# A change to a kernel

A Trainium2 kernel in raw Bass. Each change is traced through the code before it is run; then its result is given, and at the end why.

## The inputs

From the reference program:

~~~python
D_MODEL = 1024
BATCH = 1
SEQ = 256
DEPTH = 1
CHUNK = 64
N_META = 16
Q_BLOCK = 128
ROPE_THETA = 10000.0
NORM_EPS = 1e-6
NEG_INF = -1e30
FOX_HEADS = 8
FOX_HEAD_DIM = 64
DSA_HEADS = 8
Q_RANK = 256
KV_RANK = 128
QK_NOPE_DIM = 64
QK_ROPE_DIM = 32
V_HEAD_DIM = 64
IDX_HEADS = 4
IDX_HEAD_DIM = 64
IDX_ROPE_DIM = 32
IDX_TOPK_MAX = 256
N_EXPERTS = 32
TOP_K = 4
D_EXPERT = D_MODEL
SWIGLU_ALPHA = 1.702
SWIGLU_LIMIT = 7.0
EXPERT_BLOCK = 128
FOX_WIDTH = FOX_HEADS * FOX_HEAD_DIM
DSA_WIDTH = DSA_HEADS * V_HEAD_DIM
IN_SPLITS = (FOX_WIDTH, FOX_WIDTH, FOX_WIDTH, FOX_HEADS, Q_RANK, KV_RANK, QK_ROPE_DIM, IDX_HEAD_DIM, IDX_HEADS, D_MODEL, D_MODEL)
D_IN = sum(IN_SPLITS)
kernel_name = 'hybrid_fox_dsa_moe_meta_layer'
_drawn_inputs = setup_inputs
def setup_inputs(seed: int = 0) -> dict:
    key = jax.random.key(seed)
    ks = jax.random.split(key, 24)
    f32 = jnp.float32
    L = DEPTH
    def nrm(k, shape, scale):
        return jax.random.normal(k, shape, f32) * scale
    def gain(k, shape):
        return 1.0 + 0.02 * jax.random.normal(k, shape, f32)
    return {
        'x': nrm(ks[0], (BATCH, SEQ, D_MODEL), 1.0),
        'meta_tokens': nrm(ks[1], (N_META, D_MODEL), 1.0),
        'norm_mix_g': gain(ks[2], (L, D_MODEL)),
        'w_in': nrm(ks[3], (L, D_MODEL, D_IN), D_MODEL ** -0.5),
        'b_forget': nrm(ks[4], (L, FOX_HEADS), 0.1),
        'q_norm_g': gain(ks[5], (L, Q_RANK)),
        'w_uq': nrm(ks[6], (L, Q_RANK, DSA_HEADS * (QK_NOPE_DIM + QK_ROPE_DIM)), Q_RANK ** -0.5),
        'kv_norm_g': gain(ks[7], (L, KV_RANK)),
        'w_uk': nrm(ks[8], (L, DSA_HEADS, QK_NOPE_DIM, KV_RANK), KV_RANK ** -0.5),
        'w_uv': nrm(ks[9], (L, DSA_HEADS, KV_RANK, V_HEAD_DIM), KV_RANK ** -0.5),
        'w_qidx': nrm(ks[10], (L, Q_RANK, IDX_HEADS * IDX_HEAD_DIM), Q_RANK ** -0.5),
        'kidx_ln_g': gain(ks[11], (L, IDX_HEAD_DIM)),
        'kidx_ln_b': nrm(ks[12], (L, IDX_HEAD_DIM), 0.02),
        'w_branch_a': nrm(ks[13], (L, FOX_WIDTH, D_MODEL), FOX_WIDTH ** -0.5),
        'w_branch_b': nrm(ks[14], (L, DSA_WIDTH, D_MODEL), DSA_WIDTH ** -0.5),
        'w_out': nrm(ks[15], (L, D_MODEL, D_MODEL), D_MODEL ** -0.5),
        'norm_ffn_g': gain(ks[16], (L, D_MODEL)),
        'w_router': nrm(ks[17], (L, D_MODEL, N_EXPERTS), D_MODEL ** -0.5),
        'b_router': nrm(ks[18], (L, N_EXPERTS), 0.01),
        'w_gate_up': nrm(ks[19], (L, N_EXPERTS, D_MODEL, 2 * D_EXPERT), D_MODEL ** -0.5),
        'b_gate_up': nrm(ks[20], (L, N_EXPERTS, 2 * D_EXPERT), 0.01),
        'w_down': nrm(ks[21], (L, N_EXPERTS, D_EXPERT, D_MODEL), D_EXPERT ** -0.5),
        'b_down': nrm(ks[22], (L, N_EXPERTS, D_MODEL), 0.01),
        'norm_final_g': gain(ks[23], (D_MODEL,)),
    }
def setup_inputs(seed=0):
    import zlib
    import numpy as np
    out = dict(_drawn_inputs(seed))
    spreads = {}
    factors = {'kv_norm_g': 3.241, 'b_gate_up': 8.0, 'b_down': 8.0, 'norm_final_g': 2.904}
    for name, (base, spread) in spreads.items():
        noise = np.random.default_rng([zlib.crc32(name.encode()), seed]).standard_normal(out[name].shape)
        drawn = base * np.exp(spread * noise) if base else spread * noise
        out[name] = jnp.asarray(drawn.astype(out[name].dtype))
    for name, factor in factors.items():
        out[name] = (out[name] * factor).astype(out[name].dtype)
    return out
~~~

## The kernel

This version passes the check below. Parts that the changes do not touch are left out, as marked.

~~~python
import concourse.bass as bass
from concourse import mybir
from contextlib import ExitStack
P = 128
D = 1024
SEQ = 256
META = 16
KEYS = META + SEQ
CH = D // P
HEADS = 8
HD = 64
NOPE, ROPE = 64, 32
QK = NOPE + ROPE
QRANK, KVRANK = 256, 128
IH, ID = 4, 64
TOPK_SEL = 64
EXPERTS, TOPK = 32, 4
ARENA = 32352
CAP = 64
PAIRS = EXPERTS // 2
# ... lines 21 to 26 left out
MID = 8 + QRANK + KVRANK + ROPE + ID + IH
# ... lines 28 to 33 left out
K_ID, K_LT, K_ONE, K_FM, K_CM, K_IOTA, K_COS, K_SIN = 0, 128, 256, 384, 656, 928, 992, 1040
# ... lines 35 to 49 left out
UNROLL = 2
TURN_LOADS = 2 * UNROLL * EXPERT_LOADS
TURN_USES = TURN_LOADS // ESLOT
TURNS = PAIRS // UNROLL
KEPT_TURN = 5
# ... lines 55 to 65 left out
BIAS_TURN = KEPT_TURN + 1
# ... lines 67 to 105 left out
def build(nc, x, meta, w_in, b_forget, w_uq, w_uk, w_uv, w_qidx, kln_g, kln_b, w_a, w_b, w_out,
# ... lines 107 to 114 left out
    with ctx:
        def sb(name, cols, dt=f32):
            return ctx.enter_context(nc.sbuf_tensor(name, [P, cols], dt))
        def sem(name):
            return ctx.enter_context(nc.semaphore(name))
        ring = sb("ring", NSLOT * SLOT)
        kst = sb("kst", KCOLS)
        h1 = sb("h1", 2 * D)
# ... lines 123 to 127 left out
        st = sb("st", 64)
# ... lines 129 to 134 left out
        arena = sb("arena", ARENA)
# ... lines 136 to 205 left out
        braw = [hT[32 * n:32 * n + EXPERTS, D:2 * D] for n in (1, 2)]
# ... lines 207 to 214 left out
        pickg = take(4 * CAP).rearrange("p (e t j) -> p e t j", e=2, t=2)
        gz = take(2 * EXPERTS).rearrange("p (t e) -> p t e", t=2)
# ... lines 217 to 224 left out
        bdn = arena[0:EXPERTS, kept_at[at_merged]:kept_at[at_merged] + D]
        pickgT = wr[:]
        glu_end, pickgT_end = squares[:, 0:512], squares[:, 512:512 + 2 * P]
        gT = kst[0:EXPERTS, K_LT:K_LT + 2 * P]
        yr = kst[:, K_FM:K_FM + 512]
# ... lines 230 to 233 left out
        ident = kst[:, K_ID:K_ID + P]
# ... lines 235 to 238 left out
        iota = kst[:, K_IOTA:K_IOTA + CAP]
        thr = kst[:, K_THR:K_THR + SEQ // CAP]
        cos = kst[:, K_COS:K_COS + 48].rearrange("p (t n) -> p t n", t=3)
        sin = kst[:, K_SIN:K_SIN + 48].rearrange("p (t n) -> p t n", t=3)
        psum = ctx.enter_context(nc.psum_tensor("psum", [P, 8 * 512], f32))
        bank = [psum[:, n * 512:(n + 1) * 512] for n in range(8)]
        def banks(a, b):
            return psum[:, a * 512:b * 512]
# ... lines 247 to 270 left out
        filled = [sem(f"bank{n}_filled") for n in range(ROT)]
        emptied = [sem(f"bank{n}_emptied") for n in range(ROT)]
# ... lines 273 to 305 left out
        s_three = sem("third_quarter_of_projection_done")
        s_half = sem("first_half_of_projection_done")
        s_rt = sem("router_products_ready")
        s_rank = sem("ranks_counted")
        s_rkt = sem("rank_table_ready")
        s_rmx = sem("router_maximum_ready")
        s_rex = sem("router_exp_ready")
        s_mask = sem("router_mask_ready")
        s_np = sem("pass_count_ready")
# ... lines 315 to 322 stand in the diff
        s_pick = sem("pick_ready")
        s_pkg = sem("gated_picks_ready")
        s_gath = sem("pair_gathered")
        s_xg0 = sem("first_quarter_of_first_gather_in_sbuf")
        s_xg = sem("gathered_in_sbuf")
        s_pgf = sem("gated_pick_transposed")
        s_pgt = sem("gated_pick_in_sbuf")
        s_glu = sem("glu_clamped")
        s_lin = sem("features_of_odd_expert_out_of_psum")
# ... lines 332 to 335 left out
        s_sc = sem("rows_scattered")
        s_acc = [sem(f"rows_of_tile{t}_added") for t in range(2)]
# ... lines 338 to 348 left out
        s_moe = sem("vector_expert_step")
        block = ctx.enter_context(nc.Block())
        def job_bank(name):
            return bank[JOB[name] % ROT]
# ... lines 353 to 356 left out
        def fill_end(last, name):
            last.then_inc(filled[JOB[name] % ROT], 1)
        def wait_filled(eng, name):
            eng.wait_ge(filled[JOB[name] % ROT], JOB[name] // ROT + 1)
        def empty_end(last, name):
            last.then_inc(emptied[JOB[name] % ROT], 1)
# ... lines 363 to 390 left out
        def _(sp):
            sp.dma_start(h1[:, 0:D], x[0, 0:P, :]).then_inc(s_x[0], 16)
            sp.dma_start(kst[:, 0:P], consts[:, 0:P]).then_inc(s_idn, 16)
            first = slot(0)[:, 0:CH * (MID // 2)].rearrange("p (c n) -> p c n", c=CH)
            half = CH // 2
            sp.dma_start(first[:, 0:half, :], w_in_v[:, 0:half, C_MID:C_MID + MID // 2]).then_inc(s_first, 16)
            sp.dma_start(h1[:, D:2 * D], x[0, P:2 * P, :]).then_inc(s_x[1], 16)
            sp.dma_start(first[:, half:CH, :], w_in_v[:, half:CH, C_MID:C_MID + MID // 2]).then_inc(slot_loaded[0], 16)
# ... lines 399 to 449 left out
            def last_loads(base):
                for idx in range(REFILL_END + LOAD_TURNS * TURN_LOADS, PASS_LOADS):
# ... lines 452 to 454 left out
                    rows = rows_of(idx - GU_LOADS, 1) if left else down_rows(EXPERTS - 1)
# ... lines 456 to 475 left out
            def whole_pass(b):
# ... lines 477 to 483 left out
                for idx in range(REFILL_END + kept_turn * TURN_LOADS, REFILL_END + (kept_turn + 1) * TURN_LOADS):
# ... lines 485 to 490 left out
                    if idx == KEPT_LOAD[0] + ESLOT:
                        sp.dma_start(bdn, b_dn[0]).then_inc(s_bdn, 16)
# ... lines 493 to 522 left out
            ahead = last_slot_ahead()
# ... lines 524 to 583 left out
        def _(sc):
# ... lines 585 to 589 left out
            for t, (rows, _) in enumerate(TILES):
                sc.wait_ge(s_x[t], 16)
                src = h1[:, t * D:(t + 1) * D] if t < 2 else xs[0:META, 2 * D:3 * D]
# ... lines 593 to 595 left out
            def copy_out(name, dst, src):
                wait_filled(sc, name)
                empty_end(sc.activation(dst, src, ACT.Copy), name)
            def strips_out(name, dst, width):
                wait_filled(sc, name)
                for j in range(4):
                    ins = sc.activation(dst[0:META, 2, j * width:(j + 1) * width],
                                        job_bank(name)[32 * j:32 * j + META, 0:width], ACT.Copy)
                empty_end(ins, name)
            for t in range(2):
                sc.wait_ge(s_xri, t + 1)
                wait_filled(sc, ("mid", t))
                empty_end(sc.activation(mid[:, t, :], job_bank(("mid", t))[:, 0:MID], ACT.Copy,
# ... lines 609 to 630 left out
            def two_heads_out(name, dst, k, width):
                wait_filled(sc, name)
                sc.activation(dst[0:64, 2 * k, :], job_bank(name)[0:64, 0:width], ACT.Copy)
                empty_end(sc.activation(dst[0:64, 2 * k + 1, :], job_bank(name)[64:128, 0:width], ACT.Copy), name)
# ... lines 635 to 675 left out
            def output_tile(n):
                sc.wait_ge(s_pv, 2 * n + 2)
                dst = (oaT if n < 2 else obT)[:, 2 * (n % 2):2 * (n % 2) + 2, :]
                sc.activation(dst, bank[6 + n % 2].rearrange("p (c k) -> p c k", c=2), ACT.Copy).then_inc(s_on, 1)
# ... lines 680 to 696 left out
            for t in range(2):
                for n in range(2):
                    wait_emptied(sc, ("out", t, n))
                sc.activation(hs[:, t, :], h1[:, t * D:(t + 1) * D], ACT.Square,
# ... lines 701 to 704 left out
                sc.activation(hs[:, t, :].rearrange("q (b j p) -> q b j p", p=P, j=GU_ROWS),
                              h1[:, t * D:(t + 1) * D].rearrange("q (b p j) -> q b j p", p=P, j=GU_ROWS),
                              ACT.Copy, scale=st[:, 22 + t:23 + t]).then_inc(s_hs, 1)
# ... lines 708 to 712 left out
            n_pass = sc.value_load(npi[0:1, 0:1], min_val=1, max_val=SEQ // CAP)
            def rows_out(tb, o, home, read=None):
                slot_done(sc, tb, o)
                if read is not None:
                    sc.wait_ge(s_act, read)
                sc.activation(gl.rearrange("q (b j p) -> q b j p", p=P, j=DN_ROWS),
                              banks(home, home + 2).rearrange("q (b p j) -> q b j p", p=P, j=DN_ROWS),
                              ACT.Copy).then_inc(s_gl, 1)
            def sigmoid(x, src=glu):
                sc.wait_ge(s_glu, x + 1)
                sc.activation(sg, src, ACT.Sigmoid, scale=1.702).then_inc(s_sig, 1)
            def pick_out(x, home, dst=pickgT):
                sc.wait_ge(s_pgf, x + 1)
                sc.activation(dst[0:CAP, :], bank[home][0:CAP, 0:2 * P], ACT.Copy)
                sc.activation(dst[CAP:2 * CAP, :], bank[home][0:CAP, 0:2 * P], ACT.Copy).then_inc(s_pgt, 1)
# ... lines 728 to 734 stand in the diff
                pick_out(a, 7)
                if last:
                    pick_out(a + 1, 6, pickgT_end)
                    sigmoid(a + 1, glu_end)
                    down_out(tb, o + 2, 1)
                    down_out(tb, o + 3, 0)
# ... lines 741 to 746 stand in the diff
                sigmoid(a + 2)
            with sc.Fori(0, n_pass) as b:
                sc.wait_ge(s_low, b * PAIRS + 1)
                for n in range(2):
                    sc.dma_start(braw[n], b_gu[0, :, n * D:(n + 1) * D]).then_inc(s_bias, 16)
                rows_out(sc.snap(b * TURNS), -1, 6)
                sc.wait_ge(s_btf, b + 1)
                sc.activation(biasT[:].rearrange("p (h n) -> p h n", h=2),
# ... lines 755 to 766 stand in the diff
                        expert_pair(tb, u, False)
                tb = sc.snap(b * TURNS + (TURNS - 1))
                expert_pair(tb, 0, False)
                expert_pair(tb, 1, True)
            sc.activation(st[:, 60:61], st[:, 61:62], ACT.Sqrt)
            for t in range(2):
                sc.wait_ge(s_acc[t], n_pass * EXPERTS)
                sc.activation(spare, h1[:, t * D:(t + 1) * D], ACT.Square,
                              accum_out=st[:, 28 + t:29 + t]).then_inc(s_fss, 1)
# ... lines 776 to 780 left out
            for n, col in enumerate(OUT_COLS):
                sc.activation(fin[:, 1, col], fin[:, 1, col], ACT.Copy, scale=st[:, 31:32]).then_inc(s_fin1, 1)
# ... lines 783 to 785 left out
        def _(dve):
# ... lines 787 to 792 left out
            def scaled(dst, src, vec, cols):
                return v.tensor_tensor(dst, src, vec.unsqueeze(2).broadcast_to([P] + cols), ALU.mult)
            def rope4(dst1, dst2, x1, x2, c, s, tmp):
                a, b_, c_, d_ = tmp
                v.tensor_tensor(a, x1, c, ALU.mult)
                v.tensor_tensor(b_, x2, s, ALU.mult)
                v.tensor_tensor(c_, x1, s, ALU.mult)
                link(v.tensor_tensor(d_, x2, c, ALU.mult))
                v.tensor_tensor(dst1, a, b_, ALU.subtract)
                return v.tensor_tensor(dst2, c_, d_, ALU.add)
            def input_scale(t):
                rows = TILES[t][0]
                dve.wait_ge(s_ss, t + 1)
                v.tensor_scalar(st[:, 3 + t:4 + t], st[:, t:t + 1], 1.0 / D, EPS, ALU.mult, ALU.add).then_inc(s_ms, 1)
# ... lines 807 to 813 left out
                v.tensor_scalar(meta_rows, meta_rows, st[0:rows, 3 + t:4 + t], None, ALU.mult).then_inc(s_xs, 1)
# ... lines 815 to 824 left out
            def scaled_features(t):
# ... lines 826 to 828 left out
                v.tensor_tensor(xnT[:, :, col:col + rows], xr[:, :, t * P:(t + 1) * P],
                                bank[7 - t][:, 0:P].unsqueeze(1).broadcast_to([P, CH, P]), ALU.mult).then_inc(s_xn, 1)
# ... lines 831 to 846 left out
            v.tensor_tensor(z, mid[:, :, M_F:M_F + HEADS], bfor[:].unsqueeze(1).broadcast_to([P, 3, HEADS]),
                            ALU.add).then_inc(s_fz, 1)
# ... lines 849 to 853 left out
            link(v.tensor_reduce(st[:, 32:35], ki, AX.X, ALU.add))
            link(v.tensor_scalar(st[:, 32:35], st[:, 32:35], 1.0 / ID, None, ALU.mult))
            link(v.tensor_tensor(kc, ki, st[:, 32:35].unsqueeze(2).broadcast_to([P, 3, ID]), ALU.subtract))
            sqv = sq[:, 0:3 * ID].rearrange("p (t n) -> p t n", t=3)
            link(v.tensor_tensor(sqv, kc, kc, ALU.mult))
            link(v.tensor_reduce(st[:, 13:16], sqv, AX.X, ALU.add))
            dve.wait_ge(s_mss, 5)
            v.tensor_scalar(st[:, 8:10], st[:, 8:10], 1.0 / QRANK, EPS, ALU.mult, ALU.add)
            v.tensor_scalar(st[:, 10:13], st[:, 10:13], 1.0 / KVRANK, EPS, ALU.mult, ALU.add)
            v.tensor_scalar(st[:, 13:16], st[:, 13:16], 1.0 / ID, EPS, ALU.mult, ALU.add).then_inc(s_mms, 1)
# ... lines 864 to 868 left out
            for t in range(2):
                ins = v.tensor_scalar(mid[:, t, M_CQ:M_CQ + QRANK], mid[:, t, M_CQ:M_CQ + QRANK],
                                      st[:, 8 + t:9 + t], None, ALU.mult)
            ins.then_inc(s_cqn, 1)
            for t in range(3):
                ins = v.tensor_scalar(mid[:, t, M_CKV:M_CKV + KVRANK], mid[:, t, M_CKV:M_CKV + KVRANK],
                                      st[:, 10 + t:11 + t], None, ALU.mult)
            ins.then_inc(s_ckn, 1)
            link(v.tensor_tensor(kc, kc, st[:, 13:16].unsqueeze(2).broadcast_to([P, 3, ID]), ALU.mult))
            link(v.tensor_tensor(kc, kc, klng[:].unsqueeze(1).broadcast_to([P, 3, ID]), ALU.mult))
            link(v.tensor_tensor(kc, kc, klnb[:].unsqueeze(1).broadcast_to([P, 3, ID]), ALU.add))
# ... lines 880 to 882 left out
            v.tensor_tensor(lte, ltri, ident, ALU.add).then_inc(s_lte, 1)
            tmp3 = [rt[:, 48 * n:48 * n + 48].rearrange("p (t n) -> p t n", t=3) for n in range(8)]
            for n, o in enumerate((0, ID)):
                last = rope4(kk[:, :, o:o + 16], kk[:, :, o + 16:o + 32], kk[:, :, o:o + 16],
                             kk[:, :, o + 16:o + 32], cos, sin, tmp3[4 * n:4 * n + 4])
            last.then_inc(s_kk, 1)
# ... lines 889 to 892 left out
            empty_end(v.tensor_scalar(ckvT, job_bank(("ckvT", 0))[:, 0:KEYS], vT[:, V_KV:V_KV + 1], None,
                                      ALU.mult), ("ckvT", 0))
# ... lines 895 to 901 left out
            empty_end(v.tensor_scalar(nF[0:HEADS, :], job_bank("FT")[0:HEADS, 0:KEYS], -(HD ** 0.5), None,
                                      ALU.mult), "FT")
# ... lines 904 to 916 left out
            for t in range(2):
                w = WIDTH[t]
                for h in range(IH):
# ... lines 920 to 922 left out
                    ins = v.scalar_tensor_tensor(isc[:, t, 0:w], rel[:, n % 3, 0:w],
                                                 mid[:, t, M_IW + h:M_IW + h + 1], base, ALU.mult, ALU.add)
# ... lines 925 to 930 left out
                v.tensor_scalar(selb[:, t, 0:w], wrk[:, t, 0:w], TAKEN / 2, NEG, ALU.is_gt,
                                ALU.mult).then_inc(s_sel, 1)
            dve.wait_ge(s_sel, 2)
            for i in range(len(ITEMS) + 2):
                if i < len(ITEMS):
# ... lines 936 to 942 left out
                    ins = v.tensor_tensor_reduce(out=sm[:, i % 3, 0:w], in0=job_bank(("S", i))[:, 0:w],
                                                 in1=mask, scale=-scale, scalar=3e38, op0=ALU.add,
                                                 op1=ALU.min, accum_out=st[:, 16 + i % 3:17 + i % 3])
                    empty_end(ins, ("S", i))
                if 1 <= i <= len(ITEMS):
# ... lines 948 to 951 left out
                    v.tensor_scalar(prm[k // 4 % 2][:, k % 4 * 32:k % 4 * 32 + META], pr[:, k % 3, 0:META],
                                    rk[:, 32 + k:33 + k], None, ALU.mult)
                    v.tensor_scalar(pr[:, k % 3, META:w], pr[:, k % 3, META:w], rk[:, 32 + k:33 + k], None,
                                    ALU.mult).then_inc(s_pn, 1)
# ... lines 956 to 969 left out
            for m in range(4):
# ... lines 971 to 975 left out
                empty_end(v.tensor_tensor(dst, dst, job_bank(name)[:], ALU.mult), name)
            for m in range(4):
# ... lines 978 to 983 left out
                ins = v.tensor_tensor(b_, b_, job_bank(name)[:], ALU.mult)
                empty_end(ins, name)
                wait_emptied(dve, name)
                v.tensor_tensor(a, a, b_, ALU.add).then_inc(s_mg, 1)
            rk3 = rank[:].rearrange("p (t e) -> p t e", t=2)
            gt3 = gates[:].rearrange("p (t e) -> p t e", t=2)
            def pick_tile(t, col):
                return v.tensor_tensor(pick[:, t, :].rearrange("p (e j) -> p e j", e=2),
                                       iota.unsqueeze(1).broadcast_to([P, 2, CAP]),
                                       rk3[:, t, col].unsqueeze(2).broadcast_to([P, 2, CAP]), ALU.is_equal)
# ... lines 994 to 996 left out
            def gathered_first(n):
                dve.wait_ge(s_gath, n * 2 + 1)
                for k in range(2):
                    scaled(xg[:, 2 * k:2 * k + 2, :], bank[0][:, 256 * k:256 * (k + 1)].rearrange("p (c j) -> p c j", c=2),
                           vT[:, V_FFN + 2 * k:V_FFN + 2 * k + 2], [2, P]).then_inc(s_xg if k else s_xg0, 1)
            def gathered(n, first=0):
                for k in range(first, 2):
                    dve.wait_ge(s_gath, n * 2 + (k + 1))
                    scaled(xg[:, 4 * k:4 * k + 4, :], bank[k].rearrange("p (c j) -> p c j", c=4),
# ... lines 1006 to 1010 left out
            def add_projected(t, n):
                name = ("out", t, n)
                wait_filled(dve, name)
                dst = h1[:, t * D + 512 * n:t * D + 512 * (n + 1)]
                empty_end(v.tensor_tensor(dst, dst, job_bank(name), ALU.add), name)
# ... lines 1016 to 1021 left out
            def row_scale(t):
                dve.wait_ge(s_hss, t + 1)
                v.tensor_scalar(st[:, 22 + t:23 + t], st[:, 20 + t:21 + t], 1.0 / D, EPS, ALU.mult,
                                ALU.add).then_inc(s_hms, 1)
# ... lines 1026 to 1028 left out
            def choose(t):
                dve.wait_ge(s_rt, t + 1)
                link(v.scalar_tensor_tensor(lg[:, t, :], bank[7 - t][:, 0:EXPERTS], st[:, 22 + t:23 + t],
                                            brt[:], ALU.mult, ALU.add))
# ... lines 1033 to 1039 left out
                v.tensor_scalar(st[:, 24 + t:25 + t], m8[:, 0:1], -1.0, None, ALU.mult).then_inc(s_rmx, 1)
            def rank_tile(t):
                dve.wait_ge(s_rank, t + 1)
                v.scalar_tensor_tensor(rk3[:, t, 0:EXPERTS], bank[7][:, 64 + 32 * t:96 + 32 * t], RANK0,
                                       msk[:, 32 * t:32 * t + 32], ALU.add, ALU.mult).then_inc(s_rkt, 1)
# ... lines 1045 to 1054 left out
            add_projected(1, 1)
            rank_tile(0)
            features_out(1, 1)
            row_scale(1)
            choose(1)
            rank_tile(1)
            link(v.tensor_reduce(st[:, 48:49], bank[7][:, 128:160], AX.X, ALU.max))
            link(v.tensor_tensor(st[:, 52:56], thr, st[:, 48:49].broadcast_to([P, SEQ // CAP]), ALU.is_lt))
            link(v.tensor_reduce(st[:, 49:50], st[:, 52:56], AX.X, ALU.add))
            v.tensor_copy(npi[:], st[:, 49:50]).then_inc(s_np, 1)
# ... lines 1065 to 1071 stand in the diff
                dve.wait_ge(s_rex, 2)
                mlink(v.tensor_tensor(ex, ex, msk, ALU.mult))
                mlink(v.tensor_reduce(st[:, 26:28], ex.rearrange("p (t e) -> p t e", t=2), AX.X, ALU.add))
                mlink(v.reciprocal(st[:, 26:28], st[:, 26:28]))
# ... lines 1076 to 1082 stand in the diff
                    step[0] += 1
                    ins.then_inc(s_moe, 1)
                    dve.wait_ge(s_moe, first + step[0])
                return mlink
            def picks(mlink, g, pair):
                for e in range(2):
                    for t in range(2):
                        ins = v.tensor_tensor(pickg[:, e, t, :], pick[:, t, e * CAP:(e + 1) * CAP],
                                              gt3[:, t, cols(pair + e, 1)].broadcast_to([P, CAP]), ALU.mult)
# ... lines 1092 to 1095 left out
            def clamped(mlink, x, e, home, read=None, count=None, glu=glu):
                rows = banks(home, home + 2).rearrange("p (m j) -> p m j", m=8)
                def with_bias(dst, src, m):
                    return v.tensor_tensor(dst.rearrange("p (m j) -> p m j", m=8), src,
                                           bias[:, m:m + 8, cols(e, 1)].broadcast_to([P, 8, CAP]), ALU.add)
                dve.wait_ge(s_tf, x + 1)
                mlink(with_bias(glu, rows[:, :, 0:CAP], 0))
                if read is None:
                    mlink(with_bias(lin, rows[:, :, CAP:2 * CAP], 8))
                else:
                    with_bias(lin, rows[:, :, CAP:2 * CAP], 8).then_inc(read, 1)
                v.tensor_scalar(glu, glu, 7.0, None, ALU.min).then_inc(s_glu, 1)
                if read is not None:
                    dve.wait_ge(read, count)
                mlink(v.tensor_scalar(lin, lin, 7.0, -7.0, ALU.min, ALU.max))
            def activated(mlink, x, glu=glu):
                dve.wait_ge(s_sig, x + 1)
                mlink(v.scalar_tensor_tensor(lin, lin, 1.0, glu, ALU.add, ALU.mult))
                v.tensor_tensor(glu, lin, sg, ALU.mult).then_inc(s_act, 1)
            def add_rows(x):
                for t in range(2):
                    dve.wait_ge(s_sc, x * 2 + (t + 1))
                    half = h1[:, t * D:(t + 1) * D]
                    v.tensor_tensor(half, half, banks(4 + 2 * t, 6 + 2 * t), ALU.add).then_inc(s_acc[t], 1)
                for t in range(2):
                    dve.wait_ge(s_acc[t], x + 1)
            def add_last_rows(x, b):
                for t in range(2):
                    for n in range(2):
                        if n == 0:
                            dve.wait_ge(s_bank, b * 2 + (t + 1))
                        else:
                            dve.wait_ge(s_sc, x * 2 + (t + 1))
                        part = h1[:, t * D + n * 512:t * D + (n + 1) * 512]
                        ins = v.tensor_tensor(part, part, bank[4 + 2 * t + n], ALU.add)
                    ins.then_inc(s_acc[t], 1)
                for t in range(2):
                    dve.wait_ge(s_acc[t], x + 1)
            def expert_pair(mlink, tb, u, j, last, b=None):
                g = tb * UNROLL + u
                x = tb * (2 * UNROLL) + 2 * u
                pair = j * (2 * UNROLL) + 2 * u
                picks(mlink, g, pair)
                if last:
                    clamped(mlink, x + 1, pair + 1, 4, s_lin, g + 1, glu_end)
                    activated(mlink, x + 1, glu_end)
                    mlink(v.tensor_scalar(rank[:], rank[:], -float(CAP), None, ALU.add))
                    add_rows(x)
                    add_last_rows(x + 1, b)
                    return
                gathered(g + 1)
                add_rows(x)
                clamped(mlink, x + 1, pair + 1, 4, s_lin, g + 1)
                activated(mlink, x + 1)
                clamped(mlink, x + 2, pair + 2, 2, s_low, g + 2)
                add_rows(x + 1)
                activated(mlink, x + 2)
            with dve.Fori(0, n_pass) as b:
                gathered_first(b * PAIRS)
                gathered(b * PAIRS, 1)
                mlink = expert_steps(dve.snap(b * PASS_STEPS))
                v.memset(st[:, 51:52], 0.0).then_inc(s_low, 1)
                mlink(v.tensor_scalar(rk3[:, :, EXPERTS:RCOLS], rk3[:, :, 0:2], -float(CAP), None, ALU.add))
                gate_weights(mlink, b)
# ... lines 1160 to 1178 stand in the diff
                        expert_pair(mlink, tb, u, j, False)
                j = TURNS - 1
                tb = dve.snap(b * TURNS + j)
                mlink = expert_steps(dve.snap(b * PASS_STEPS + j * TURN_STEPS + FIRST_STEPS))
                expert_pair(mlink, tb, 0, j, False)
                expert_pair(mlink, tb, 1, j, True, b)
            dve.wait_ge(s_gfin, 16)
            v.tensor_tensor(fin[:, 1, :], h1[:, D:2 * D], gfin, ALU.mult).then_inc(s_fg, 1)
            dve.wait_ge(s_fss, 2)
            v.tensor_scalar(st[:, 30:32], st[:, 28:30], 1.0 / D, EPS, ALU.mult, ALU.add).then_inc(s_fms, 1)
# ... lines 1189 to 1191 left out
            for col in OUT_COLS:
                v.scalar_tensor_tensor(fin[:, 0, col], h1[:, col], st[:, 30:31], gfin[:, col],
                                       ALU.mult, ALU.mult).then_inc(s_fin, 1)
        @block.tensor
        def _(pe):
            mm = nc.tensor.matmul
            tr = nc.tensor.transpose
            def loaded(n):
                pe.wait_ge(slot_loaded[n % NSLOT], 16 * (n // NSLOT + 1))
            def used(last, n):
                last.then_inc(wide_used[n % ESLOT], 1)
# ... lines 1203 to 1205 left out
            for _ in range(WARM_UP):
                mm(bank[7][:, 0:MID], mid[:, 2, 0:P], mid[:, 2, :], start=True, stop=True)
            pe.wait_ge(s_idn, 16)
            pe.wait_ge(s_vec, 32)
            tr(job_bank("vec")[:, 0:V_FFN], vraw[0:V_FFN, :], ident[0:V_FFN, 0:V_FFN])
            ffn = gain.rearrange("q (p j) -> q j p", j=GU_ROWS)
            for j in range(GU_ROWS):
                ins = tr(job_bank("vec")[:, V_FFN + j * GU_LOADS:V_FFN + (j + 1) * GU_LOADS], ffn[:, j, :],
                         ident[0:GU_LOADS, 0:GU_LOADS])
            fill_end(ins, "vec")
            def input_rows(t):
# ... lines 1217 to 1221 left out
                tokens = h1 if t < 2 else xs
                for n in range(2 if t < 2 else 1):
                    name = ("xT", t, n)
                    fill_begin(pe, name)
                    for c in range(4 if t < 2 else CH):
                        ins = tr(job_bank(name)[:, c * rows:(c + 1) * rows],
                                 tokens[0:rows, t * D + (4 * n + c) * P:t * D + (4 * n + c + 1) * P],
                                 ident[0:rows, 0:rows])
                    fill_end(ins, name)
            half = MID // 2
            def mid_block(t, s, c0=0, c1=CH):
# ... lines 1233 to 1237 left out
                for c in range(c0, c1):
# ... lines 1239 to 1242 left out
                    ins = mm(job_bank(name)[:, s * half:(s + 1) * half], xr[:, c, t * P:(t + 1) * P],
                             win(s, half)[:, c, :], start=c == 0, stop=c == CH - 1)
                if s == 1 and c1 == CH:
                    fill_end(ins, name)
            def scale_along(t):
                pe.wait_ge(s_xri, t + 1)
                mm(bank[7 - t][:, 0:P], st[:, 3 + t:4 + t].broadcast_to([P, P]), ident, start=True,
# ... lines 1250 to 1261 left out
            def meta_strips(name, width, weight):
                fill_begin(pe, name)
                chunks = CH if weight(0, 1) is not None else 1
                for c in range(chunks):
                    for j in range(4):
                        lhs = xnT[:, c, 0:META] if chunks > 1 else ckvT[:, 0:META]
                        ins = mm(job_bank(name)[32 * j:32 * j + META, 0:width], lhs, weight(j, c),
# ... lines 1269 to 1272 left out
            meta_strips(("mid", 2), q, lambda j, c: win(j // 2, half)[:, c, (j % 2) * q:(j % 2 + 1) * q])
# ... lines 1274 to 1276 left out
            fill_end(tr(job_bank("vec2")[:, 0:n], vraw[LATENT:LATENT + n, :],
                        ident[LATENT:LATENT + n, LATENT:LATENT + n]), "vec2")
            def feature_major(name, s, k, cols, width):
                fill_begin(pe, name)
                loaded(s)
                for c in range(CH):
                    ins = mm(job_bank(name)[:, 0:width], win(s)[:, c, k * P:(k + 1) * P],
# ... lines 1284 to 1292 left out
            for c in range(2):
                for t in range(2):
                    ins = tr(job_bank(name)[:, c * SEQ + t * P:c * SEQ + (t + 1) * P],
                             mid[:, t, M_CQ + c * P:M_CQ + (c + 1) * P], ident)
# ... lines 1297 to 1300 left out
            for t, (rows, col) in enumerate(TILES):
                ins = tr(job_bank(name)[:, col:col + rows], mid[0:rows, t, M_CKV:M_CKV + KVRANK],
                         ident[0:rows, 0:rows])
# ... lines 1304 to 1309 left out
            for k in range(4):
                ins = tr(job_bank("ukT")[:, k * P:(k + 1) * P], wuk[:, k * P:(k + 1) * P], ident)
# ... lines 1312 to 1315 left out
            for t, (rows, col) in enumerate(TILES):
                ins = tr(job_bank(name)[0:QK, col:col + rows], kk[0:rows, t, :], ident[0:rows, 0:rows])
# ... lines 1318 to 1354 left out
            def index_dots(t):
                wait_emptied(pe, ("qiT", t))
                for h in range(IH):
                    name = ("dots", t, h)
                    fill_begin(pe, name)
                    half = slice(h % 2 * ID, (h % 2 + 1) * ID)
# ... lines 1361 to 1503 left out
            def residual_features(t, n):
# ... lines 1505 to 1507 left out
                for c in range(4):
                    ins = tr(job_bank(name)[:, c * P:(c + 1) * P],
                             strided(h1[:, t * D:(t + 1) * D], 4 * n + c, GU_ROWS), ident)
                fill_end(ins, name)
            def route(t, n):
                wait_emptied(pe, ("hT", t, n))
                wrv = wr[:].rearrange("p (c e) -> p c e", c=CH)
                for c in range(4 * n, 4 * n + 4):
                    ins = mm(bank[7 - t][:, 0:EXPERTS], hT[:, c, t * P:(t + 1) * P], wrv[:, c, :],
# ... lines 1517 to 1519 left out
            def gather(k):
                for c in range(4):
                    for t in range(2):
                        ins = mm(bank[k][:, c * P:(c + 1) * P], hs[:, t, (4 * k + c) * P:(4 * k + c + 1) * P],
                                 pick[:, t, :], start=t == 0, stop=t == 1)
                ins.then_inc(s_gath, 1)
            def gather_first(t, k):
                for c in range(4):
                    ins = mm(bank[k][:, c * P:(c + 1) * P], hs[:, t, (4 * k + c) * P:(4 * k + c + 1) * P],
# ... lines 1529 to 1548 left out
            def bias_features():
                for m in range(2 * CH):
                    h, c = divmod(m, CH)
                    part = slice(32 * (h + 1), 32 * (h + 1) + EXPERTS)
                    ins = tr(bank[h][:, c * EXPERTS:(c + 1) * EXPERTS], strided(braw[h], c, DN_ROWS),
                             ident[part, part])
# ... lines 1555 to 1558 left out
            rb = bank[7]
            mm(rb[:, 64:96], ltri, mk[0], start=True, stop=True)
            mm(rb[:, 96:160], ones, mk[0].unsqueeze(1).broadcast_to([P, 2, EXPERTS]), start=True,
# ... lines 1562 to 1570 left out
            mm(rb[:, 96:128], ltri, mk[1], start=False, stop=False)
            mm(rb[:, 128:160], ones, mk[1], start=False, stop=True).then_inc(s_rank, 1)
# ... lines 1573 to 1578 left out
            n_pass = pe.value_load(npi[0:1, 0:1], min_val=1, max_val=SEQ // CAP)
# ... lines 1580 to 1582 left out
            def features(x, home):
                pe.wait_ge(s_gl, x + 1)
                for m in range(CH):
                    ins = tr(bank[home + m // 4][:, (m % 4) * P:(m % 4 + 1) * P], gl[:, m * P:(m + 1) * P], ident)
                ins.then_inc(s_tf, 1)
            def arrived(tb, o):
# ... lines 1589 to 1591 left out
                if 0 <= n < len(REFILL_PARTS) and passes[0] is not None:
                    pe.wait_ge(part_loaded[n], passes[0][n])
            def first_half(o):
                left = PASS_LOADS - 1 - (TURNS - 1) * TURN_LOADS - GU_LOADS - o
                pe.wait_ge(half_loaded[left], ahead[0])
            def gate_up(tb, o, e, home, fresh, between, before_end, kept=None, ending=False,
                        first_pass_rows=None):
                for c in range(CH):
                    k, j = divmod(c, GU_ROWS)
                    if c == 0 and first_pass_rows is not None:
                        pe.wait_ge(s_xg0, first_pass_rows)
                    elif c == (2 if first_pass_rows is not None else 0) or c == 4:
                        if fresh is not None:
                            pe.wait_ge(s_xg, fresh + (c // 4 + 1))
                    if ending and j == 0:
                        first_half(o + k)
                    if j == (GU_ROWS // 2 if ending else 0):
                        arrived(tb, o + k)
                        if o + k == GU_LOADS - 1 and e == 1:
                            pe.wait_ge(s_ahead, ahead[1])
# ... lines 1612 to 1615 left out
                    is_kept = kept is not None and k == 1 and j >= KEPT_FROM[kept]
                    if is_kept and kept == 0 and j == KEPT_FROM[0]:
                        pe.wait_ge(s_kept, kept_loads[0])
                    for n in range(2):
                        for h in range(2):
                            part = w[:, h * D + n * 512:h * D + (n + 1) * 512]
                            if is_kept:
                                piece = kept_at[KEPT_BASE[kept] + (j - KEPT_FROM[kept]) * 4 + 2 * h + n]
                                part = arena[:, piece:piece + PIECE]
                            ins = mm(bank[home + n][h * CAP:(h + 1) * CAP, :], xg[:, c, e * CAP:(e + 1) * CAP],
                                     part, start=c == 0, stop=c == CH - 1)
                        if c == n == 0 and first_pass_rows is not None:
                            ins.then_inc(s_eighth, 1)
                    used(ins, idx)
                    if c == 3 and between is not None:
                        between()
            def pick_rows(x, e, home=7):
                for t in range(2):
                    ins = tr(bank[home][0:CAP, t * P:(t + 1) * P], pickg[:, e, t, :], ident)
                ins.then_inc(s_pgf, 1)
            def down_chunk(c, w, first, last, home=1, rows=glu):
                for n in range(2):
                    ins = mm(bank[home][n * CAP:(n + 1) * CAP, :], rows[:, c * CAP:(c + 1) * CAP],
                             w[:, n * 512:(n + 1) * 512], start=first, stop=last)
                return ins
            def down(tb, o, x, ending=False):
                pe.wait_ge(s_act, x + 1)
                if ending:
                    first_half(o)
                else:
                    arrived(tb, o)
                idx = GU_LOADS + o
                for c in range(CH):
                    if ending and c == CH // 2:
                        arrived(tb, o)
# ... lines 1651 to 1674 stand in the diff
                    for t in range(2):
                        pe.wait_ge(s_acc[t], x + 1)
                pe.wait_ge(s_low, g + 1)
                gate_up(tb, o, 1, 2, None, None, even_gates, kept, ending)
                pick_rows(x, 0)
                down(tb, o + 2, x, ending)
                pe.wait_ge(s_pick, g + 1)
                gather(0)
                pe.wait_ge(s_y, x + 1)
                gather(1)
                scatter(x)
                gate_up(tb, o + 3, 0, 2, g * 2 + 2, odd_features, even_rows_added, None, ending)
# ... lines 1687 to 1693 stand in the diff
                    if left == 0 and c == CH - 1:
                        pe.wait_ge(wide_loaded[idx % ESLOT], b * (16 * PASS_USES) + 16 * PASS_USES)
                elif left == 0 and q == QUARTERS - 1:
                    pe.wait_ge(s_seventh, ahead[0])
                elif q < QUARTERS - 1:
                    pe.wait_ge(quarter_loaded[left, q], ahead[0])
                else:
                    pe.wait_ge(wide_loaded[idx % ESLOT], b * (16 * PASS_USES) + 16 * PASS_USES)
            def end_down(idx, b, c0, c1, home, rows):
# ... lines 1703 to 1707 left out
            def last_pair(tb, b):
                u = UNROLL - 1
                g = tb * UNROLL + u
                x = tb * (2 * UNROLL) + 2 * u
                first = PASS_LOADS - ESLOT
                pe.wait_ge(s_low, g + 1)
                for c in range(CH):
# ... lines 1715 to 1719 left out
                    for n in range(2):
                        for h in range(2):
                            ins = mm(bank[2 + n][h * CAP:(h + 1) * CAP, :], xg[:, c, CAP:2 * CAP],
# ... lines 1723 to 1733 left out
                scatter(x)
                end_down(first + 3, b, CH // 4, CH, 0, glu_end)
                for t in range(2):
                    pe.wait_ge(s_acc[t], x + 1)
                scatter(x + 1, pickgT_end, True)
# ... lines 1739 to 1741 left out
            with pe.Fori(0, n_pass) as b:
                x = pe.snap(b * EXPERTS)
                ahead[0] = pe.snap(b * 16 + 16)
                ahead[1] = pe.snap(b * 32 + 32)
                arrivals = (QUARTERS, 1, 1)
                passes[0] = [pe.snap(b * (16 * n) + 16 * n) for n in arrivals]
                def biases_loaded():
                    pe.wait_ge(s_bias, b * 32 + 32)
                kept_loads[0] = pe.snap(b * (16 * KEPT_LOADS) + 16 * KEPT_LOADS)
                gate_up(pe.snap(b * TURNS), -GU_LOADS, 0, 6, x, None, biases_loaded,
                        first_pass_rows=pe.snap(b + 1))
                bias_features()
                features(x, 4)
                with pe.Fori(0, KEPT_TURN) as j:
                    tb = pe.snap(b * TURNS + j)
                    for u in range(UNROLL):
                        expert_pair(tb, u)
# ... lines 1759 to 1777 stand in the diff
                        expert_pair(tb, u)
                tb = pe.snap(b * TURNS + (TURNS - 1))
                expert_pair(tb, 0, True)
# ... lines 1781 to 1787 stand in the diff
def _constants(np):
    k = np.zeros((P, KCOLS), np.float32)
    r = np.arange(P)
    k[:, K_ID:K_ID + P] = np.eye(P)
    k[:, K_LT:K_LT + P] = r[:, None] < r[None, :]
    k[:, K_ONE:K_ONE + P] = 1.0
    k[:, K_FM + KEYS - P:K_FM + KEYS] = np.where(r[None, :] > r[:, None], NEG, 0.0)
    k[0:64, K_CM + KEYS - 64:K_CM + KEYS] = NEG
    k[:, K_IOTA:K_IOTA + CAP] = RANK0 + np.arange(CAP)
    k[:, K_THR:K_THR + SEQ // CAP] = CAP * np.arange(SEQ // CAP) - (np.arange(SEQ // CAP) == 0)
    half = ROPE // 2
    inv = (np.float32(10000.0) ** (-np.arange(half, dtype=np.float32) / np.float32(half))).astype(np.float32)
    for t, (rows, col) in enumerate(TILES):
        ang = ((col + r).astype(np.float32)[:, None] * inv[None, :]).astype(np.float32)
        k[:, K_COS + half * t:K_COS + half * (t + 1)] = np.cos(ang.astype(np.float64))
        k[:, K_SIN + half * t:K_SIN + half * (t + 1)] = np.sin(ang.astype(np.float64))
# ... lines 1804 to 1826 left out
~~~

## The check

Each version is built for the chip and then run in the instruction-level simulator with its race detector on. The run must end, and the outputs must be finite and agree with the reference within bounds. A version can fail by a data race, a semaphore race, a deadlock, NaN or inf, wrong values, a read of memory that it has not written, or a refusal by the build. The simulator fills memory that was never written with NaN and refuses most reads of bytes that still belong to an earlier tile.

## Change 1, to the kernel above

~~~diff
--- before.py
+++ after.py
@@ -315,8 +315,6 @@
         s_bdn = sem("down_biases_loaded")
         s_gzf = sem("gates_transposed")
         s_gT = sem("gates_by_expert_in_sbuf")
-        s_bm = sem("gated_down_biases_ready")
-        s_ba = [sem(f"down_biases_of_tile{t}_added") for t in range(2)]
         s_gl = sem("gate_up_rows_in_sbuf")
         s_tf = sem("gate_up_transposed")
         s_pick0 = sem("first_pick_ready")
@@ -728,7 +726,7 @@
             def down_out(tb, o, home):
                 slot_done(sc, tb, o)
                 sc.activation(yr, bank[home], ACT.Copy).then_inc(s_y, 1)
-            def expert_pair(tb, u, last):
+            def expert_pair(tb, u, last, b=None):
                 a = tb * (2 * UNROLL) + 2 * u
                 o = 2 * EXPERT_LOADS * u
                 rows_out(tb, o + 1, 2, a + 1)
@@ -741,6 +739,9 @@
                     return
                 down_out(tb, o + 2, 1)
                 sigmoid(a + 1)
+                if b is not None:
+                    sc.wait_ge(s_gzf, b + 1)
+                    sc.activation(gT, bank[0][0:EXPERTS, 0:2 * P], ACT.Copy).then_inc(s_gT, 1)
                 rows_out(tb, o + 4, 2, a + 2)
                 pick_out(a + 1, 7)
                 down_out(tb, o + 5, 1)
@@ -755,12 +756,13 @@
                               banks(0, 2).rearrange("p (h n) -> p h n", h=2)[:, :, 0:CH * EXPERTS],
                               ACT.Copy).then_inc(s_bT, 1)
                 sigmoid(b * EXPERTS)
-                with sc.Fori(0, BIAS_TURN) as j:
+                with sc.Fori(0, KEPT_TURN) as j:
                     tb = sc.snap(b * TURNS + j)
                     for u in range(UNROLL):
                         expert_pair(tb, u, False)
-                sc.wait_ge(s_gzf, b + 1)
-                sc.activation(gT, bank[1][0:EXPERTS, 0:2 * P], ACT.Copy).then_inc(s_gT, 1)
+                tb = sc.snap(b * TURNS + KEPT_TURN)
+                for u in range(UNROLL):
+                    expert_pair(tb, u, False, b if u == UNROLL - 1 else None)
                 with sc.Fori(BIAS_TURN, TURNS - 1) as j:
                     tb = sc.snap(b * TURNS + j)
                     for u in range(UNROLL):
@@ -1065,7 +1067,7 @@
             dve.wait_ge(s_np, 1)
             n_pass = dve.value_load(npi[0:1, 0:1], min_val=1, max_val=SEQ // CAP)
             bias = biasT[:].rearrange("p (m e) -> p m e", e=EXPERTS)
-            STEPS, FIRST_STEPS = 3, 1 + 4 + 4
+            STEPS, FIRST_STEPS = 3, 1 + 5 + 4
             TURN_STEPS = 2 * UNROLL * STEPS
             PASS_STEPS = FIRST_STEPS + (EXPERTS - 1) * STEPS + 1
             def gate_weights(mlink, b):
@@ -1076,7 +1078,8 @@
                 mlink(v.tensor_tensor(gt3, ex.rearrange("p (t e) -> p t e", t=2),
                                       st[:, 26:28].unsqueeze(2).broadcast_to([P, 2, EXPERTS]), ALU.mult))
                 dve.wait_ge(s_bT, b + 1)
-                v.tensor_scalar(gz, gt3, st[:, 50:51], None, ALU.mult)
+                mlink(v.tensor_scalar(gz, gt3, st[:, 50:51], None, ALU.mult))
+                v.memset(st[:, 50:51], 0.0)
             def expert_steps(first):
                 step = [0]
                 def mlink(ins):
@@ -1160,19 +1163,7 @@
                 x = b * EXPERTS
                 clamped(mlink, x, 0, 4)
                 activated(mlink, x)
-                with dve.Fori(0, BIAS_TURN) as j:
-                    tb = dve.snap(b * TURNS + j)
-                    mlink = expert_steps(dve.snap(b * PASS_STEPS + j * TURN_STEPS + FIRST_STEPS))
-                    for u in range(UNROLL):
-                        expert_pair(mlink, tb, u, j, False)
-                for t in range(2):
-                    dve.wait_ge(s_bm, b * 2 + (t + 1))
-                    half = h1[:, t * D:(t + 1) * D]
-                    v.tensor_tensor(half, half, banks(4 + 2 * t, 6 + 2 * t), ALU.add).then_inc(s_ba[t], 1)
-                for t in range(2):
-                    dve.wait_ge(s_ba[t], b + 1)
-                v.memset(st[:, 50:51], 0.0)
-                with dve.Fori(BIAS_TURN, TURNS - 1) as j:
+                with dve.Fori(0, TURNS - 1) as j:
                     tb = dve.snap(b * TURNS + j)
                     mlink = expert_steps(dve.snap(b * PASS_STEPS + j * TURN_STEPS + FIRST_STEPS))
                     for u in range(UNROLL):
@@ -1651,24 +1642,37 @@
                     ins = down_chunk(c, eslot(idx)[:, c * D:(c + 1) * D], c == 0, c == CH - 1)
                     if c % 2 == 1:
                         used(ins, idx)
-            def scatter(x, picked=pickgT, each_bank=False):
+            def scatter(x, picked=pickgT, each_bank=False, biased=False):
                 pe.wait_ge(s_pgt, x + 1)
                 pe.wait_ge(s_y, x + 1)
                 for t in range(2):
                     for n in range(2):
                         ins = mm(bank[4 + 2 * t + n], picked[n * CAP:(n + 1) * CAP, t * P:(t + 1) * P],
-                                 yr[n * CAP:(n + 1) * CAP, :], start=True, stop=True)
+                                 yr[n * CAP:(n + 1) * CAP, :], start=True, stop=not biased)
                         if each_bank and n == 0:
                             ins.then_inc(s_bank, 1)
-                    ins.then_inc(s_sc, 1)
+                    if not biased:
+                        ins.then_inc(s_sc, 1)
+                if biased:
+                    for t in range(2):
+                        for n in range(2):
+                            ins = mm(bank[4 + 2 * t + n], gT[:, t * P:(t + 1) * P], bdn[:, n * 512:(n + 1) * 512],
+                                     start=False, stop=True)
+                        ins.then_inc(s_sc, 1)
+            def gates_by_expert():
+                for t in range(2):
+                    ins = tr(bank[0][0:EXPERTS, t * P:(t + 1) * P], gz[:, t, :], ident)
+                ins.then_inc(s_gzf, 1)
             ahead, passes, kept_loads = [None, None], [None], [None]
-            def expert_pair(tb, u, ending=False, kept=None):
+            def expert_pair(tb, u, ending=False, kept=None, b=None):
                 g = tb * UNROLL + u
                 x = tb * (2 * UNROLL) + 2 * u
                 o = 2 * EXPERT_LOADS * u
                 def odd_features():
                     pe.wait_ge(s_acc[0], x + 1)
                     features(x + 1, 4)
+                    if b is not None:
+                        gates_by_expert()
                 def even_gates():
                     pe.wait_ge(s_pkg, g + 1)
                 def even_rows_added():
@@ -1687,7 +1691,10 @@
                 pick_rows(x + 1, 1)
                 down(tb, o + 5, x + 1, ending)
                 features(x + 2, 2)
-                scatter(x + 1)
+                if b is not None:
+                    pe.wait_ge(s_gT, b + 1)
+                    pe.wait_ge(s_bdn, ahead[0])
+                scatter(x + 1, biased=b is not None)
             def end_part(idx, c, parts, b):
                 left, q = PASS_LOADS - 1 - idx, c * QUARTERS // parts
                 if c * QUARTERS % parts:
@@ -1759,19 +1766,7 @@
                 passes[0] = None
                 tb = pe.snap(b * TURNS + KEPT_TURN)
                 for u in range(UNROLL):
-                    expert_pair(tb, u, False, u)
-                for t in range(2):
-                    ins = tr(bank[1][0:EXPERTS, t * P:(t + 1) * P], gz[:, t, :], ident)
-                ins.then_inc(s_gzf, 1)
-                pe.wait_ge(s_bdn, ahead[0])
-                for t in range(2):
-                    pe.wait_ge(s_acc[t], x + 4 * BIAS_TURN)
-                pe.wait_ge(s_gT, b + 1)
-                for t in range(2):
-                    for n in range(2):
-                        ins = mm(bank[4 + 2 * t + n], gT[:, t * P:(t + 1) * P], bdn[:, n * 512:(n + 1) * 512],
-                                 start=True, stop=True)
-                    ins.then_inc(s_bm, 1)
+                    expert_pair(tb, u, False, u, b if u == UNROLL - 1 else None)
                 with pe.Fori(BIAS_TURN, TURNS - 1) as j:
                     tb = pe.snap(b * TURNS + j)
                     for u in range(UNROLL):
@@ -1781,7 +1776,6 @@
                 last_pair(tb, b)
                 for t in range(2):
                     pe.wait_ge(s_acc[t], x + EXPERTS)
-                    pe.wait_ge(s_ba[t], b + 1)
 _INS = ['x', 'meta_tokens', 'w_in', 'b_forget', 'w_uq', 'w_uk', 'w_uv', 'w_qidx', 'kidx_ln_g', 'kidx_ln_b',
         'w_branch_a', 'w_branch_b', 'w_out', 'norm_mix_g', 'norm_ffn_g', 'q_norm_g', 'kv_norm_g',
         'w_router', 'b_router', 'w_gate_up', 'b_gate_up', 'w_down', 'b_down', 'norm_final_g']
~~~

### Trace

1. The hunks, in order.
   - Semaphores: `s_bm` and `s_ba` go.
   - ScalarE `expert_pair` gains `b`. With it set, after `sigmoid(a + 1)` it waits `s_gzf >= b + 1`, copies `bank[0][0:32, 0:256]` to `gT` and raises `s_gT`.
   - ScalarE loop: `Fori(0, KEPT_TURN)`, then turn 5 written out with `b` on u = 1. The copy from bank 1 goes.
   - `FIRST_STEPS` goes from 1+4+4 to 1+5+4.
   - `gate_weights`: the `gz` write is under `mlink`, then `st[:, 50:51]` is set to 0.
   - VectorE: two loops and the bias add become `Fori(0, TURNS - 1)`.
   - TensorE: `scatter` gains `biased` (four K = 32 matmuls added into banks 4 to 7), and `gates_by_expert` transposes `gz` into bank 0. `expert_pair` gains `b`, with waits on `s_gT` and `s_bdn`. The old block after turn 5 and the final `s_ba` wait go.

2. Names and arguments. PE calls `expert_pair(tb, u, False, u, b if u == UNROLL - 1 else None)` against `(tb, u, ending, kept, b)`, so `kept=u` is kept. ScalarE passes `b` as its fourth argument. `TURNS` = 16/2 = 8 and `BIAS_TURN` = 6, so ScalarE runs turns 0–4, 5, 6 and 7, as PE does. VectorE runs 0–6 and then 7. Printed uses of `s_bm` and `s_ba` are all removed.

3. Does the `s_moe` count still match? Before the turns in a pass: one `mlink` on `rk3`; in `gate_weights` the product, the reduce, the reciprocal, `gt3` and now `gz`, which is 5; in `clamped` with `read=None` the glu bias, the lin bias and the lin clamp, 3; in `activated` 1. The sum is 10 = 1+5+4. A pair expert gives 2 in `clamped` and 1 in `activated`, so `STEPS` = 3 holds. The last turn has 3 for expert x+2 of u = 0, and so on, plus the `rank` subtract, which is the trailing +1. `PASS_STEPS` is derived from `FIRST_STEPS`, so pass 1 starts at the right base.

4. The memset of `st[:, 50:51]`. The `gz` instruction reads that column. Its `mlink` increments `s_moe` and waits before the memset is issued, so write-after-read is closed. The next read is in pass b+1, after dozens of VectorE steps that carry semaphores. Pass 0 uses the starting value, whose setting is in left-out lines; the old code read the same column at the same place. Later passes get `gz` = 0, so the down bias enters h1 once.

5. Is bank 0 free at `gates_by_expert`? Take turn 5, u = 1, b = 0: g = 11, x = 22. PE runs `gather(0)` into bank 0, then `gather(1)` into bank 1, then `scatter(x)`. Then `gate_up(tb, o + 3, 0, 2, g * 2 + 2, odd_features, ...)` waits at c = 0 for `s_xg >= 25`. Twelve gathers (0 to 11) give 24 increments, and the 25th belongs to gather 12, k = 0, the half in which `scaled` reads `bank[k]` = bank 0. The increment itself sits in left-out lines, but the c = 0 wait only makes sense against it. `between()` runs after c = 3, so the transposes come after VectorE has left bank 0. Bank 1, which VectorE reads in the other half, is another bank.

6. Who writes bank 0 next, and is ScalarE done? The next visible writer is the next pair's `gather(0)`. PE has by then passed `pe.wait_ge(s_gT, b + 1)` before its own `scatter(x + 1, ...)`. `down` writes bank 1 by default and `gate_up` writes banks 2 and 3. So the ScalarE copy has bank 0 alone.

7. Could the new ScalarE wait stall a cycle? ScalarE reaches it after `sigmoid(a + 1)`, which needs `s_glu` from VectorE's `clamped(x + 1)`, which needs `features(x + 1, 4)`. PE issues the `gz` transposes directly after those features, with no wait between. `features(x + 1)` needs `s_gl` from `rows_out(tb, o + 1, ...)`, earlier in ScalarE's order. PE then waits `s_gT` after `features(x + 2, 2)`, which itself needs `rows_out(tb, o + 4, ...)`, issued after the `gT` copy. Nothing points backwards.

8. `s_bdn`. SP starts the load at `idx == KEPT_LOAD[0] + ESLOT`; its waits there are partly left out. Old PE waited after the whole u = 1 pair; new PE waits just before that pair's last scatter. Every `used(...)` of turn 5 comes before both points, since `down(tb, o + 5, ...)` precedes the scatter, so any wait on slot uses is met equally. The count `ahead[0]` = 16b + 16 is one DMA per pass. The WAR against kept pieces belongs to SP's unchanged lines.

9. `gz` and `gT`. `gz` is written in `gate_weights`, long before PE reads it; PE passes `s_act`, raised later by VectorE, so the write has completed. `gT` lies in `kst` columns 128 to 383, the old `ltri` and `ones`, whose printed matmuls are finished by then. In pass b+1 the ScalarE write waits for `s_gzf` = b+2, behind the previous pass's biased matmuls on PE's in-order stream.

10. Accumulation. The first round is `start=True, stop=False` into banks 4, 5, 6, 7, M = 128, N = 512, so each whole bank is cleared and written. The second round is `start=False, stop=True` over the same columns and partitions. The Trainium skill's PSUM page says the clear covers only the bank written, so bank 5's start cannot undo bank 4. `gT` and `bdn` both begin at partition 0 with 32 rows: [32, 128] against [32, 512], legal.

11. Row tiles. Banks 5 and 7 first take rows from partitions 64–127 (n = 1), then from 0–31. The PSUM page warns that different row tiles must not write one bank at the same time. Are they close? Order is b4, b5, b6, b7, then bias b4, b5, b6, b7. Three 512-column matmuls lie between the two writes of bank 5, and three between those of bank 7. Bias b4 shares rows 0–31 with b6, and the bias matmuls share rows with each other, so they run one after another; the tensor engine page says matmuls start and complete in program order. Bank 7's first write ends before bias b4 does. An overlap in one bank does not arise, though this remains the tightest spot.

12. `s_sc`. Biased scatter skips the first-round increments and gives one per t after the second round, still two per expert. VectorE's `s_sc >= x * 2 + (t + 1)` therefore sees both contributions, and `add_rows` sums rows plus bias into h1. The `stop` marks are closed before that read.

13. Removed waits. The old block held `s_acc` at x + 24, `s_gT`, `s_bdn` and `s_ba`. The next pair writes bank 7 in `pick_rows(x, 0)` after `even_gates`, `s_pkg >= g + 1`; VectorE raises that in `picks`, after `add_rows` of the previous pair, which waits on both `s_acc`. Banks 4 to 6 follow through the same point. The end of the pass keeps `s_acc >= x + EXPERTS`, and ScalarE's final wait on `n_pass * EXPERTS` now covers the bias too.

14. Weighing. No fault appears in counts, bank ownership or order. The riskiest new access is the transpose into bank 0 in the middle of `gate_up`, closed by `pe.wait_ge(s_xg, fresh + (c // 4 + 1))` on one side and `pe.wait_ge(s_gT, b + 1)` on the other. Remaining doubt is the mixed row tiles in banks 5 and 7 and SP's unseen waits. The forecast is a pass.

Verdict before the run: it passes the check (chance of passing: 83 in 100).

### Result

The version passed the check. It also gave the right result on a Trainium2 chip.

## Why change 1 passed

A near version failed with a data race:

~~~text
RaceCondition: Single-core race (core 0)
READ(arena) without proper synchronization with prior op WRITE(arena) which is DVE instruction #418, but this READ is only synchronized with DVE instructions through #417.
Prior Instruction I-2193 : DVE TensorTensor out=[dt.float32@arena_set+3072:[[32352, 128], [1, 512]]] in=[dt.float32@psum_set+2048:[[4096, 128], [128, 8], [1, 64]], dt.float32@biasT_set:R[DVE_tmp_2194][[512, 128], [32, 8], [0, 64]]] op=AluOpType.add  update:S[vector_expert_step]++1
[cut]
~~~

From that version to this one:

~~~diff
--- before.py
+++ after.py
@@ -742,5 +742,5 @@
                 if b is not None:
                     sc.wait_ge(s_gzf, b + 1)
-                    sc.activation(gT, bank[1][0:EXPERTS, 0:2 * P], ACT.Copy).then_inc(s_gT, 1)
+                    sc.activation(gT, bank[0][0:EXPERTS, 0:2 * P], ACT.Copy).then_inc(s_gT, 1)
                 rows_out(tb, o + 4, 2, a + 2)
                 pick_out(a + 1, 7)
@@ -1068,5 +1068,5 @@
             n_pass = dve.value_load(npi[0:1, 0:1], min_val=1, max_val=SEQ // CAP)
             bias = biasT[:].rearrange("p (m e) -> p m e", e=EXPERTS)
-            STEPS, FIRST_STEPS = 3, 1 + 5 + 3
+            STEPS, FIRST_STEPS = 3, 1 + 5 + 4
             TURN_STEPS = 2 * UNROLL * STEPS
             PASS_STEPS = FIRST_STEPS + (EXPERTS - 1) * STEPS + 1
@@ -1662,5 +1662,5 @@
             def gates_by_expert():
                 for t in range(2):
-                    ins = tr(bank[1][0:EXPERTS, t * P:(t + 1) * P], gz[:, t, :], ident)
+                    ins = tr(bank[0][0:EXPERTS, t * P:(t + 1) * P], gz[:, t, :], ident)
                 ins.then_inc(s_gzf, 1)
             ahead, passes, kept_loads = [None, None], [None], [None]
@@ -1672,4 +1672,6 @@
                     pe.wait_ge(s_acc[0], x + 1)
                     features(x + 1, 4)
+                    if b is not None:
+                        gates_by_expert()
                 def even_gates():
                     pe.wait_ge(s_pkg, g + 1)
@@ -1686,13 +1688,10 @@
                 gather(1)
                 scatter(x)
-                if b is not None:
-                    gates_by_expert()
                 gate_up(tb, o + 3, 0, 2, g * 2 + 2, odd_features, even_rows_added, None, ending)
                 pick_rows(x + 1, 1)
-                if b is not None:
-                    pe.wait_ge(s_gT, b + 1)
                 down(tb, o + 5, x + 1, ending)
                 features(x + 2, 2)
                 if b is not None:
+                    pe.wait_ge(s_gT, b + 1)
                     pe.wait_ge(s_bdn, ahead[0])
                 scatter(x + 1, biased=b is not None)
~~~

The place where the near version broke is the `s_moe` count. Each `mlink` raises `s_moe` and waits for `first + step[0]`, so `first` must equal all the steps already issued, those of earlier passes included. Within a pass, the steps before the turns are 1 for `rk3`, 5 in `gate_weights` (the change put `gz` under `mlink`), 3 in `clamped` and 1 in `activated`: 10, which `1 + 5 + 4` states.

The near version had `1 + 5 + 3`, which is 9. In pass 0, turn 0, the first link waits for 9 + 1 = 10, already reached, so it holds nothing back. The message fits: DVE #418, a bias add with `update:S[vector_expert_step]++1`, is read under synchronization only through #417. Its PSUM offset, 2048, is bank 4 in elements, matching `mlink(with_bias(glu, rows[:, :, 0:CAP], 0))` with home 4. The read is likely `v.tensor_scalar(glu, glu, 7.0, None, ALU.min)`; the message does not name it.

The rule comes from the code's counting together with the Trainium skill's VectorE page: the DRAIN does not make a same-engine read after write safe, and in this kernel the wait on `s_moe` is what has to cover the write. No chip result is shown for the near version; this version was right there.

The trace in hindsight. Step 3 decided it: it recounted 10 = 1+5+4, the sum the near version has one short. The pass total agrees: 10 + 7·12 + 6 + 3 + 1 = 104, equal to 10 + 31·3 + 1.

Step 13 is false in "The old block held s_acc at x + 24, s_gT, s_bdn and s_ba": the block removed after turn 5 on PE held the first three only. The `s_ba` waits stood at the end of PE's pass and in VectorE's removed block.

Step 8 rested on SP lines left out, step 5 on the left-out increment of `s_xg`, step 13 on the left-out one of `s_pkg`, and step 4 on the unseen first value of `st[:, 50:51]`. The simulator pass and the right chip result show no fault from these or from the row tiles of step 11.

To carry over. When a change adds a counted step to a prologue whose total is the base of later semaphore waits, recount every increment against the constant; one short lets a same-engine read pass before its write.
